# A change to a kernel

A Trainium2 kernel in raw Bass. Each change is traced through the code before it is run; then its result is given, and at the end why.

## The inputs

From the reference program:

~~~python
D_MODEL = 2048
BATCH = 1
SEQ = 256
DEPTH = 1
MIX_WIDTH = D_MODEL
ATTN_WIDTH = MIX_WIDTH // 2
SSM_WIDTH = MIX_WIDTH - ATTN_WIDTH
ATTN_HEAD_DIM = 128
ATTN_HEADS = ATTN_WIDTH // ATTN_HEAD_DIM
MOBA_BLOCK = 256
MOBA_TOPK = 3
Q_CHUNK = 32
SSM_HEAD_DIM = 64
SSM_HEADS = SSM_WIDTH // SSM_HEAD_DIM
SSM_GROUPS = 2
SSM_HEADS_PER_GROUP = SSM_HEADS // SSM_GROUPS
SSM_STATE = 128
SSM_CONV = 4
SSD_CHUNK = 128
XBC_WIDTH = SSM_WIDTH + 2 * SSM_GROUPS * SSM_STATE
IN_COLS = 3 * ATTN_WIDTH + SSM_WIDTH + XBC_WIDTH + SSM_HEADS
SPLIT_POINTS = (ATTN_WIDTH, 2 * ATTN_WIDTH, 3 * ATTN_WIDTH,
                3 * ATTN_WIDTH + SSM_WIDTH, 3 * ATTN_WIDTH + SSM_WIDTH + XBC_WIDTH)
D_FF = 5632
FFN_CONV = 3
EPS = 1e-6
N_META = 16
CONV_W = D_MODEL // 2
N_CONV_GROUPS = 16
CONV_K = 3
RWKV_W = D_MODEL // 2
HEAD_N = 64
N_RWKV_HEADS = RWKV_W // HEAD_N
DECAY_LORA = 96
AAA_LORA = 96
GATE_LORA = 256
FFN_K = 3
RMS_EPS = 1e-6
GN_EPS = 64e-5
DECAY_SCALE = math.exp(-0.5)
def setup_inputs(seed=0):
    out = dict(first_inputs(seed))
    for name, value in second_inputs(seed + 1).items():
        if name != "x":
            out[name + "_2"] = value
    return out
def setup_inputs(seed=0):
    import zlib
    import numpy as np
    out = dict(_drawn_inputs(seed))
    spreads = {}
    factors = {'q_norm_w': 8.0,
     'k_norm_w': 8.0,
     'ssm_norm_w': 3.129,
     'norm2_w': 3.046,
     'ffn_conv_b': 3.011,
     'w_decay_up_2': 126.365,
     'a_up_2': 4.12,
     'a0_2': 3.118,
     'k_k_2': 200.0,
     'k_a_2': 8.184,
     'ln_x_w_2': 200.0,
     'ln_x_b_2': 200.0,
     'meta_tokens_2': 3.142,
     'g_pre_mix_2': 4.021,
     'r_k_2': 7.415,
     'g_post_mix_2': 7.663,
     'g_pre_ffn_2': 5.379,
     'g_post_ffn_2': 7.916,
     'w0_2': 8.0}
    for name, (base, spread) in spreads.items():
        noise = np.random.default_rng([zlib.crc32(name.encode()), seed]).standard_normal(out[name].shape)
        drawn = base * np.exp(spread * noise) if base else spread * noise
        out[name] = __import__('jax').numpy.asarray(drawn.astype(out[name].dtype))
    for name, factor in factors.items():
        out[name] = (out[name] * factor).astype(out[name].dtype)
    return out
~~~

## The kernel

This version passes the check below. Parts that the changes do not touch are left out, as marked.

~~~python
import math
from contextlib import ExitStack
import concourse.bass as bass
from concourse import mybir
ALU = mybir.AluOpType
ACT = mybir.ActivationFunctionType
F32 = mybir.dt.float32
F32R = mybir.dt.float32r
AX_X = mybir.AxisListType.X
P = 128
BIG = 1.0e30
class Semaphores:
# ... lines 13 to 21 left out
    def at(self, name, again=0):
        return self.sem, again * len(self.names) + (self.start + self.names.index(name) + 1)
# ... lines 24 to 37 left out
):
# ... lines 39 to 75 left out
    S = Semaphores(nc)
    landed = [S[f"raw_landed_{j}"] for j in range(NSLOT)]
    rw_pe = [Tally(S[f"rw_tensor_{x}"], "scores l2 l2t tbt l4 l4t p2m l8 p3m ta p4m tk lp pn tv tm akv "
                                        "tr tb um step0 step1 step2") for x in range(2)]
# ... lines 80 to 94 left out
        before = int(name[1]) if what in ("sq", "add", "ss") else HI_NORMS.index(name)
# ... lines 96 to 111 left out
        at = sum(r[1] for r in rows)
# ... lines 113 to 228 left out
    for at, names in enumerate((("l2", "l2t", "l4", "l4t"), ("l8", "lp", "pn", "tt"))):
# ... lines 230 to 292 left out
        table, ends, at, want = [], [], 0, 0
# ... lines 294 to 341 left out
    with nc.Block() as block:
# ... lines 343 to 569 left out
        def _(act):
# ... lines 571 to 897 left out
            hi_group(u + 16)
            low_out(Z_B, c_a0, 8)
            def kk_square(q):
                act.wait_ge(S["kk_scaled"], 2 * q + 2)
                act.activation(scratch(q), M["kk_cur"][:], ACT.Square).then_inc(S["kk_sq"], 1)
            def kk_root(q):
                act.wait_ge(S["kk_max"], q + 1)
                act.activation(scratch(q), scratch(q), ACT.Ln).then_inc(S["kk_root"], 1)
                act.wait_ge(S["kk_root"], 2 * q + 1)
                act.activation(scratch(q), scratch(q), ACT.Exp, scale=-0.5) \
                    .then_inc(S["kk_root"], 1)
            uc = u + 20
            uo = stream.unit0["out2"]
            def decay_exp(dst, src, t, sign):
                act.activation(Z[:, dst, t], Z[:, src, t], ACT.Exp, scale=sign * DECAY) \
                    .then_inc(S["decay_exp"], 1)
            first, others = slice(0, 2), slice(2, RW)
            kk_square(0)
            act.wait_ge(S["decay_prev"], 1)
            decay_exp(Z_A, Z_A, first, -1)
            decay_exp(Z_K, Z_R, first, 1)
            decay_exp(Z_R, Z_R, first, -1)
            hi(uc, 0)
            kk_root(0)
            hi(uc + 1, 1)
            act.dma_start(M["w_low"][:], g_up_2.rearrange("(a p) n -> p a n", p=P)) \
                .then_inc(S["low_landed"], 16)
            act.wait_ge(S["decay_prev"], 2)
            decay_exp(Z_A, Z_A, others, -1)
            hi(uc + 2, 2)
            decay_exp(Z_K, Z_R, others, 1)
            hi(uc + 3, 3)
            decay_exp(Z_R, Z_R, others, -1)
            for n in range(4, BEFORE_LOOP):
                hi(uc + n, n % 4)
            now = [0]
            def until(slot):
                while now[0] < slot:
                    yield
            def gn_square(q):
                act.wait_ge(S["gn_centred"], q + 1)
                act.activation(M["t2"][:], heads(Z_A, q), ACT.Square).then_inc(S["gn_sq"], 1)
            def gn_root(q):
                act.wait_ge(S["gn_used"], q + 1)
                act.activation(M["t2"][:], M["t2"][:], ACT.Ln).then_inc(S["gn_root"], 1)
                act.wait_ge(S["gn_root"], 2 * q + 1)
                act.activation(M["t2"][:], M["t2"][:], ACT.Exp, scale=-0.5) \
                    .then_inc(S["gn_root"], 1)
            def kk_roots():
                for q in range(1, 4):
                    yield from until(K_SQUARE[q])
                    kk_square(q)
                    yield from until(K_ROOT[q])
                    kk_root(q)
            def gn_roots():
                for q in range(3):
                    yield from until(G_BEGIN[q] + 2)
                    gn_square(q)
                    yield from until(G_ROOT[q])
                    gn_root(q)
            def conv_hi(tiles):
                y = y_conv(tiles.start, tiles.stop - tiles.start)
                act.activation(MIX_HI[:, tiles], y[:, :, TC3], ACT.Copy) \
                    .then_inc(S["mix_hi"], 1)
            def first_conv_hi():
                yield from until(LAST_UNIT_0 + 1)
                act.wait_ge(S["cv_done"], 2)
                act.wait_ge(S["unit_used"], uo - 3)
                conv_hi(slice(0, 4))
            side = [kk_roots(), gn_roots(), first_conv_hi()]
            def serve():
                for n, s in HI_SLOT.items():
                    if s == now[0]:
                        hi(uc + n, n % 4)
                for steps in side:
                    next(steps, None)
                now[0] += 1
            def stage(x, i, st):
                pe_at, dve_at, done_at = rw_pe[x].at, rw_dve[x].at, S[f"rw_scalar_{x}"]
                if st == 1:
# ... lines 978 to 983 stand in the diff
                    act.wait_ge(*dve_at("p2", i))
                    act.activation(M["l4"][0:RB], four(4, 0), ACT.Copy).then_inc(done_at, 1)
                elif st == 3:
                    act.wait_ge(*dve_at("p3", i))
                    act.activation(M["l8"][0:RB], four(4, 0), ACT.Copy).then_inc(done_at, 1)
                    act.activation(M["rhs"][0:RB, :, 0:64],
                                   psum[0:RB, 4, 256:512].rearrange("p (h k) -> p h k", k=64),
                                   ACT.Copy).then_inc(done_at, 1)
                elif st == 5:
                    act.wait_ge(*dve_at("lp", i))
                    act.activation(M["pn"][0:RB], four(4, P), ACT.Copy).then_inc(done_at, 1)
                    act.activation(M["kv_tok"][0:RB, 1], psum[0:RB, 4, 256:512], ACT.Copy) \
                        .then_inc(done_at, 1)
                elif st == 6:
                    act.wait_ge(*dve_at("t", i))
                    act.activation(M["rhs"][0:RB, :, 64:P],
                                   psum[0:RB, 4, P:P + 256].rearrange("p (h k) -> p h k", k=64),
                                   ACT.Copy).then_inc(done_at, 1)
# ... lines 1002 to 1008 stand in the diff
            assert now[0] == N_SLOT
            for n, s in HI_SLOT.items():
                if s >= N_SLOT:
                    hi(uc + n, n % 4)
            act.wait_ge(S["cv_done"], 4)
            conv_hi(slice(4, 8))
            hi(uo + 4, 0)
            hi(uo + 5, 1)
            gn_square(3)
            hi(uo + 6, 2)
            hi(uo + 7, 3)
            act.wait_ge(S["gn_done"], 3)
            act.activation(MIX_HI[:, 8:14], Z[:, Z_A, 0:6, PAD + T0 - LEAD:RT], ACT.Copy) \
                .then_inc(S["mix_hi"], 1)
            hi(uo + 8, 0)
            hi(uo + 9, 1)
            gn_root(3)
            hi(uo + 10, 2)
            hi(uo + 11, 3)
            hi_group(uo + 12)
            act.wait_ge(S["gn_done"], 4)
            act.activation(MIX_HI[:, 14:16], Z[:, Z_A, 6:8, PAD + T0 - LEAD:RT], ACT.Copy) \
                .then_inc(S["mix_hi"], 1)
            go = stream.group0["out2"]
            hi_group(uo + 16)
            for d in range(8):
                if d < 7:
                    hi(uo + 20 + 2 * d, 2 * d % 4)
                    hi(uo + 21 + 2 * d, (2 * d + 1) % 4)
                if d == 1:
                    act.activation(head_par[:, 3:4], ones[:, 0:1], ACT.Sqrt) \
                        .then_inc(S["root_table"], 1)
                mixed, sq, n = M["mixed"], M["squares2"], T3
                if d % 2 == 0 and d < 6:
                    continue
                if d == 7:
                    act.wait_ge(S["last_column"], 2)
                    act.activation(sq[:, 6, 0:n], mixed[:, 14, TC3], ACT.Square) \
                        .then_inc(S["mix_sq"], 1)
                    hi(uo + 34, 2)
                    act.wait_ge(S["evicted"], go + 16)
                    act.activation(sq[:, 7, 0:n], mixed[:, 15, TC3], ACT.Square) \
                        .then_inc(S["mix_sq"], 1)
                    continue
                act.wait_ge(S["evicted"], go + 9 + d)
                if d < 6:
                    t = slice(2 * d - 2, 2 * d + 2)
                    half = sq[:, 0:4, 0:n] if d == 1 else sq[:, 4:8, 0:n]
                    if d == 5:
                        act.wait_ge(S["mix_add"], 1)
                else:
                    t = slice(2 * d, 2 * d + 2)
                    half = sq[:, 2 * d - 8:2 * d - 6, 0:n]
                    act.wait_ge(S["mix_add"], 2)
                act.activation(half, mixed[:, t, TC3], ACT.Square).then_inc(S["mix_sq"], 1)
                act.wait_ge(S["mix_sq"], (d + 1) // 2 if d < 6 else d - 2)
                for k in range(t.start, t.stop):
                    act.activation(mixed[:, k, TC3], mixed[:, k, TC3], ACT.Identity,
                                   scale=col(c_postmix + k)).then_inc(S["mix_scaled"], 1)
            act.wait_ge(*norm_at("n3", "ss", 1))
            act.wait_ge(S["root_table"], 2)
            act.activation(rstd[:, 0:T3], psum[:, 7, 0:T3], ACT.Sqrt, scale=1.0 / D,
                           bias=head_par[:, 5:6]).then_inc(S["post_norm"], 1)
            act.wait_ge(S["mix_sq"], 6)
            for k in (14, 15):
                act.activation(M["mixed"][:, k, TC3], M["mixed"][:, k, TC3], ACT.Identity,
                               scale=col(c_postmix + k)).then_inc(S["mix_scaled"], 1)
            hi(uo + 35, 3)
            u = stream.unit0["ffn2"]
            def tiles_hi(g):
                for k in range(4 * g, 4 * g + 4):
                    act.wait_ge(S["post"], 4 + g if g else k + 1)
                    act.activation(MIX_HI[:, k], resid[:, k, TC3], ACT.Identity,
                                   scale=col(c_preffn + k)).then_inc(S["norm_hi"], 1)
            def pre_square(j):
                if j >= 2:
                    act.wait_ge(S["pre_add"], j - 1)
                half = M["squares2"][:, 0:4] if j == 0 else M["squares2"][:, 4:8]
                if j == 0:
                    act.wait_ge(*norm_at("n3", "ss", 1))
# ... lines 1089 to 1108 left out
        def _(dve):
# ... lines 1110 to 1877 left out
                    yield from until(GE[f"c{q}"] + 1)
                    dve.wait_ge(S["evicted"], gc + LOOP_IN2.index(f"c{q}") + 1)
                    dve.tensor_tensor(gate_c[:, :, TCS], gate_c[:, :, TCS], over(rstd[:, TCS], 1, 2),
                                      ALU.mult).then_inc(S["cv_step"], 1)
                    yield from until(GE[f"h{q}"] + 1)
                    dve.wait_ge(S["evicted"], gc + LOOP_IN2.index(f"h{q}") + 1)
                    yield from conv_taps(q)
            def y_of(q):
                return heads(Z_A, q)[:, :, PAD:RT]
            def gn_centre(q):
                b = 2 if q < 3 else 4
                dve.wait_ge(S["gn_mean"], q + 1)
                dve.scalar_tensor_tensor(out=y_of(q), in0=psum[:, b:b + 2, 0:T2], scalar=-1.0 / 64,
                                         in1=y_of(q), op0=ALU.mult, op1=ALU.add) \
                    .then_inc(S["gn_centred"], 1)
            def gn_variance(q):
                b = 2 if q < 3 else 4
                dve.wait_ge(S["gn_ss"], q + 1)
                dve.tensor_scalar(M["t2"][:], psum[:, b:b + 2, 0:RT], 1.0 / 64, GN_EPS, ALU.mult,
                                  ALU.add).then_inc(S["gn_used"], 1)
            def gn_scale(q):
                dve.wait_ge(S["gn_root"], 2 * q + 2)
                link(dve.tensor_tensor(heads(Z_A, q), heads(Z_A, q), M["t2"][:], ALU.mult))
                yield
                for j in (2 * q, 2 * q + 1):
                    y = Z[:, Z_A, j]
                    link(dve.tensor_scalar(y, y, col(c_lnw + j), col(c_lnb + j), ALU.mult, ALU.add))
                yield
                dve.wait_ge(S["bonus_made"], q + 1)
                link(dve.tensor_tensor(y_of(q), y_of(q), bonus[:, 2 * q:2 * q + 2, PAD:RT], ALU.add))
            def gn_gate(q):
                b = 2 if q < 2 else 6
                dve.wait_ge(S["gate_made"], q + 1)
                dve.tensor_tensor(y_of(q), y_of(q), psum[:, b:b + 2, 0:T2], ALU.mult) \
                    .then_inc(S["gn_done"], 1)
            def group_norms():
                for q in range(3):
                    yield from until(G_BEGIN[q] + 1)
                    gn_centre(q)
                    yield from until(G_BEGIN[q] + 3)
                    gn_variance(q)
                    yield from until(G_ROOT[q] + 1)
                    yield from gn_scale(q)
                    yield
                    if q < 2:
                        gn_gate(q)
            def conv_lo(n, tiles):
                dve.wait_ge(S["mix_hi"], 4 + n)
                y = y_conv(tiles.start, tiles.stop - tiles.start)
                dve.tensor_tensor(MIX_LO[:, tiles], y[:, :, TC3],
                                  MIX_HI[:, tiles].bitcast(F32), ALU.subtract) \
                    .then_inc(S["mix_lo"], 1)
            def first_conv_lo():
                yield from until(LAST_UNIT_0 + 2)
                conv_lo(0, slice(0, 4))
            side = [scan_inputs(), convs(), group_norms(), first_conv_lo()]
            def serve():
                for n, s in LO_SLOT.items():
                    if s == now[0]:
                        lo(uc + n, n % 4)
                if now[0] in GROUP_END and now[0] >= PRE:
                    leave_loop(GROUP_END.index(now[0]))
                for steps in side:
                    for _ in range(3 if now[0] < PRE else 2):
                        next(steps, None)
                if now[0] in GROUP_END and now[0] < PRE:
                    leave_loop(GROUP_END.index(now[0]))
                now[0] += 1
            def stage(x, i, st):
                q, tt = 2 * (i // 3) + x, i % 3
                pe_at, own_at, done_at = rw_pe[x].at, rw_dve[x].at, S[f"rw_vector_{x}"]
                state = M[STATE[x]]
                steps = psum[:, STEP_BANK:STEP_BANK + 3]
                if st == 0:
                    if tt == 0:
                        if i:
                            dve.wait_ge(S[f"rw_end_{x}"], i)
                        dve.memset(state[:], 0.0).then_inc(S[f"rw_s_{x}"], 1)
                    dve.wait_ge(*pe_at("scores", i))
                    masked(x, "ldt", 5, AT_LT, "m_ldt", 0)
# ... lines 1958 to 1963 stand in the diff
                    dve.tensor_tensor(M["p"][0:RB], M["ldt"][0:RB], over(M["ident32"][0:RB], 1, 4),
                                      ALU.add).then_inc(done_at, 1)
                elif st == 1:
                    dve.wait_ge(*pe_at("l2t", i))
                    dve.tensor_copy(M["l2"][0:RB], four(4, 0)).then_inc(done_at, 1)
                elif st == 2:
                    dve.wait_ge(*pe_at("p2m", i))
                    dve.tensor_copy(M["l4t"][0:RB], four(4, P)).then_inc(done_at, 1)
                    dve.tensor_tensor(M["p"][0:RB], four(4, 2 * P), M["p"][0:RB], ALU.add) \
                        .then_inc(done_at, 1)
                elif st == 3:
                    dve.wait_ge(*pe_at("ta", i))
                    dve.wait_ge(*own_at("p2", i))
                    dve.tensor_tensor(M["p"][0:RB], four(4, P), M["p"][0:RB], ALU.add) \
                        .then_inc(done_at, 1)
                elif st == 4:
                    dve.wait_ge(*pe_at("tk", i))
                    dve.wait_ge(*own_at("p3", i))
                    dve.tensor_tensor(M["p"][0:RB], four(4, 0), M["p"][0:RB], ALU.add) \
                        .then_inc(done_at, 1)
                    dve.tensor_copy(M["kv_tok"][0:RB, 0], psum[0:RB, 4, P:P + 256]) \
                        .then_inc(done_at, 1)
                elif st == 5:
                    dve.wait_ge(*pe_at("tv", i))
                    dve.tensor_copy(M["lp"][0:RB], four(4, 0)).then_inc(done_at, 1)
                elif st == 6:
                    dve.wait_ge(*pe_at("akv", i))
                    dve.wait_ge(*rw_act[x].at("pn", i))
                    dve.tensor_tensor(M["tt"][0:RB], four(4, 0), M["pn"][0:RB], ALU.add) \
                        .then_inc(done_at, 1)
                elif st == 7:
                    dve.wait_ge(*pe_at("tb", i))
                    dve.tensor_copy(M["trb"][0:RB], psum[0:RB, 5, 0:AT_TB + 256]) \
                        .then_inc(done_at, 1)
                elif st == 8:
                    dve.wait_ge(*pe_at("um", i))
                    dve.tensor_tensor(
                        ru[:].rearrange("k p (c t) -> k p c t", t=RC),
                        steps[:, :, AT_RU:AT_RU + 64].rearrange("k c (p t) -> k p c t", p=2),
                        heads(Z_R, q)[:, :, RB * tt:RB * tt + RB].rearrange(
                            "k p (c t) -> k p c t", t=RC), ALU.add).then_inc(done_at, 1)
                    dve.tensor_tensor(
                        mt[:], steps[:, :, AT_MT:AT_MT + 128].rearrange("k c (p j) -> k c p j", p=2),
                        over(over(M["ident64"][:], 1, 2), 1, 3), ALU.add).then_inc(done_at, 1)
                else:
                    c = st - 9
                    dve.wait_ge(*pe_at(f"step{c}", i))
                    w = M["wc"][:, 2 * q:2 * q + 2, 3 * tt + c:3 * tt + c + 1]
                    dve.tensor_tensor(
                        state[:],
                        steps[:, c, AT_ST:AT_ST + 128].rearrange("k (p j) -> k p j", p=2),
                        w.to_broadcast([P, 2, 64]), ALU.mult).then_inc(S[f"rw_s_{x}"], 1)
                    if c == 2:
                        dve.tensor_copy(
                            heads(Z_A, q)[:, :, RB * tt:RB * tt + RB].rearrange(
                                "k p (c t) -> k p c t", t=RC),
                            steps[:, :, AT_Y:AT_Y + 64].rearrange("k c (p t) -> k p c t", p=2)) \
                            .then_inc(S[f"rw_end_{x}"], 1)
# ... lines 2022 to 2028 stand in the diff
            assert now[0] == N_SLOT
            for steps in side:
                at_once(steps)
            for n, s in LO_SLOT.items():
                if s >= N_SLOT:
                    lo(uc + n, n % 4)
            mixed = M["mixed"]
            u, g0 = stream.unit0["out2"], stream.group0["out2"]
            conv_lo(1, slice(4, 8))
            gn_centre(3)
            gn_gate(2)
            def out_half(n, next_units):
                i, b = divmod(n, 2)
                leave(u + 4 * i + 3 + b, (g0 + n) % 2, mixed[:, 2 * n:2 * n + 2, TC3], T3,
                      how="copied")
                for k in range(2):
                    lo(next_units + k, 2 * b + k)
            def mixed_lo(n, tiles):
                dve.wait_ge(S["mix_hi"], 4 + n)
                dve.tensor_tensor(MIX_LO[:, 8 + tiles.start:8 + tiles.stop],
                                  Z[:, Z_A, tiles, PAD + T0 - LEAD:RT],
                                  MIX_HI[:, 8 + tiles.start:8 + tiles.stop].bitcast(F32),
                                  ALU.subtract).then_inc(S["mix_lo"], 1)
            out_half(0, u + 4)
            out_half(1, u + 6)
            gn_variance(3)
            mixed_lo(2, slice(0, 6))
            out_half(2, u + 8)
            out_half(3, u + 10)
            at_once(gn_scale(3))
            gn_gate(3)
            out_half(4, u + 12)
            out_half(5, u + 14)
            mixed_lo(3, slice(6, 8))
            out_half(6, u + 16)
            out_half(7, u + 18)
            with dve.Fori(0, 3) as i:
                for b in range(2):
                    leave(u + 4 * i + (18 + 2 * b), (g0 + b) % 2,
                          mixed[:, bass.ds(4 * i + 2 * b, 2), TC3], T3, how="added")
                    for k in range(2):
                        lo(u + 4 * i + (20 + 2 * b + k), 2 * b + k)
            leave(u + 30, g0 % 2, mixed[:, 12:14, TC3], T3, how="added")
            lo(stream.unit0["ffn2"], 0)
            lo(stream.unit0["ffn2"] + 1, 1)
            dve.wait_ge(S["root_table"], 1)
            dve.memset(head_par[:, 5:6], EPS).then_inc(S["root_table"], 1)
            last = 2 * ((g0 + 1) % 2)
            dve.wait_ge(S["last_column"], 1)
            dve.tensor_tensor(mixed[:, 14, TC3], psum[:, last, 0:T3], mixed[:, 14, TC3], ALU.add) \
                .then_inc(S["last_column"], 1)
            dve.wait_ge(S["unit_used"], u + 32)
            dve.tensor_tensor(mixed[:, 15, TC3], psum[:, last + 1, 0:T3], mixed[:, 15, TC3],
                              ALU.add).then_inc(S["evicted"], 1)
            u = stream.unit0["ffn2"]
            lo(u + 2, 2)
            dve.wait_ge(S["post_norm"], 1)
            dve.reciprocal(rstd[:, 0:T3], rstd[:, 0:T3]).then_inc(S["post_norm"], 1)
            dve.wait_ge(S["post_norm"], 2)
            sq = M["squares2"]
            def scaled(g):
                dve.wait_ge(S["mix_scaled"], 4 * g + 4)
                m = mixed[:, 4 * g:4 * g + 4, TC3]
                link(dve.tensor_tensor(m, m, over(rstd[:, 0:T3], 1, 4), ALU.mult))
            def tile_post(k):
                dve.wait_ge(S["mix_scaled"], k + 1)
                m = mixed[:, k, TC3]
                link(dve.tensor_tensor(m, m, rstd[:, 0:T3], ALU.mult))
                dve.tensor_tensor(resid[:, k, TC3], resid[:, k, TC3], m, ALU.add) \
                    .then_inc(S["post"], 1)
            def added(g):
                t = slice(4 * g, 4 * g + 4)
                dve.tensor_tensor(resid[:, t, TC3], resid[:, t, TC3], mixed[:, t, TC3], ALU.add) \
                    .then_inc(S["post"], 1)
            def tiles_lo(g):
                norm_lo("n4", c_preffn, TC3, range(4 * g, 4 * g + 4))
            def pre_add(j):
                dve.wait_ge(S["pre_sq"], j + 1)
                if j > 1:
                    dve.wait_ge(S["pre_add"], j - 1)
# ... lines 2109 to 2138 left out
        def _(pe):
# ... lines 2140 to 2666 left out
            def early(x, i, st, j):
# ... lines 2668 to 2670 left out
                if st == 0:
# ... lines 2672 to 2694 left out
                elif st == 1:
                    pe.wait_ge(*dve_at("rkt", i))
                    if together:
                        pe.wait_ge(*rw_dve[1 - x].at("t", j))
                        pe.wait_ge(*rw_act[1 - x].at("rhs_v", j))
                    each_tile(done, M["ldt"], tile_of("ld"), 4, 0)
                    each_tile(done, M["ld"], tile_of("ldt"), 4, P)
                    turned(done, q, tt, Z_B, 7, 0)
                elif st == 2:
                    pe.wait_ge(*act_at("l2t_out", i))
                    pe.wait_ge(*dve_at("l2_out", i))
                    each_tile(done, M["l2t"], tile_of("l2"), 4, 0)
                    each_tile(done, M["l2"], tile_of("l2t"), 4, P)
                    each_tile(done, M["l2"], tile_of("p"), 4, 2 * P)
                elif st == 3:
                    pe.wait_ge(*act_at("l4_out", i))
                    pe.wait_ge(*dve_at("p2", i))
                    each_tile(done, M["l4t"], tile_of("l4"), 4, 0)
                    each_tile(done, M["l4"], tile_of("p"), 4, P)
                    turned(done, q, tt, Z_A, 4, 256)
                elif st == 4:
                    pe.wait_ge(*act_at("rhs_a", i))
                    pe.wait_ge(*dve_at("p3", i))
                    each_tile(done, M["l8"], tile_of("p"), 4, 0)
                    turned(done, q, tt, Z_K, 4, P)
                else:
                    pe.wait_ge(*dve_at("kv_k", i))
                    if tt == 0:
                        pe.wait_ge(S["v_made"], 2 * q + 2)
                    each_tile(done, M["lo"], tile_of("p"), 4, 0)
                    each_tile(done, M["p"], lambda s, h: M["ident32"][s], 4, P)
                    turned(done, q, tt, Z_V, 4, 256)
            def late(x, i, st, j):
                q, tt = 2 * (i // 3) + x, i % 3
                dve_at, act_at, done = rw_dve[x].at, rw_act[x].at, S[f"rw_tensor_{x}"]
                together = 0 <= j < 6
                if st == 6:
                    pe.wait_ge(*dve_at("lp", i))
                    pe.wait_ge(*act_at("kv_v", i))
                    each_tile(done, M["lp"], tile_of("pn"), 4, 0)
                    each_tile(done, M["akt"], lambda s, h: kv[s, 1, 64 * h:64 * h + 64], 4, P, 64)
                elif st == 7:
                    pe.wait_ge(*dve_at("t", i))
                    if together:
                        pe.wait_ge(*rw_dve[1 - x].at("rkt", j))
                    each_tile(done, M["tt"], tile_of(RBT[x]), 5, 0)
                    each_tile(done, M["tt"], lambda s, h: b_tok[s, 64 * h:64 * h + 64], 5, AT_TB, 64)
                elif st == 8:
                    pe.wait_ge(*dve_at("trb", i))
                    pe.wait_ge(*act_at("rhs_v", i))
                    if together:
                        pe.wait_ge(*rw_act[1 - x].at("b_tok", j))
                    by_head(rhs_part(0), t_rbt, AT_RU, RC, True, True)
                    by_head(rhs_part(0), t_b, AT_MT, 64, False, True).then_inc(done, 1)
                else:
                    c, state = st - 9, M[STATE[x]]
                    if c == 0:
                        pe.wait_ge(*dve_at("mt", i))
                        by_head(t_b, rhs_part(1), AT_ST, 64)
                        by_head(tok(kv, 0), tok(kv, 1), AT_ST, 64)
                    pe.wait_ge(S[f"rw_s_{x}"], 10 * (i // 3) + 1 + 3 * tt + c)
                    if c == 2:
                        by_head(rhs_part(1), t_rbt, AT_Y, RC, chunks=(1,))
                        by_head(tok(kv, 1), tile_of(RKT[x]), AT_Y, RC, chunks=(1,))
                    for p in range(2):
                        for e in range(2):
                            at = AT_Y + RC * p
                            pe.matmul(psum[halfp[e], STEP_BANK + c, at:at + RC], state[halfp[e], p],
                                      ru[halfp[e], p, RC * c:RC * c + RC], start=False, stop=True,
                                      skip_group_check=True)
                    for p in range(2):
                        for e in range(2):
                            at = AT_ST + 64 * p
                            mm = pe.matmul(psum[halfp[e], STEP_BANK + c, at:at + 64],
                                           mt[halfp[e], c, p], state[halfp[e], p], start=False,
                                           stop=True, skip_group_check=True)
                    mm.then_inc(done, 1)
                    if c == 1:
                        by_head(rhs_part(1), t_rbt, AT_Y, RC, chunks=(0, 2))
                        by_head(tok(kv, 1), tile_of(RKT[x]), AT_Y, RC, chunks=(0, 2))
            for _ in range(PRE):
                fill()
            for g in range(STAGES):
# ... lines 2778 to 2787 stand in the diff
            pe.wait_ge(S["evicted"], g0)
            pe.wait_ge(S["gn_used"], 3)
            pe.wait_ge(S["mix_lo"], 4)
            for i in range(4):
                for j in range(2):
                    for b in range(2):
                        if j == 0:
                            bank_free(g0 + 2 * i + b)
                        unit(u + 4 * i + 2 * j + b, 2 * j + b, (g0 + b) % 2, MIX_HI, MIX_LO,
                             4 * j, T3, j == 0, j == 1)
                    if i == 0 and j == 0:
                        gn_gate(2)
                        gn_mean(3)
                        pe.wait_ge(S["mix_lo"], 5)
                if i == 0:
                    gn_gate(3)
                    gn_squares(3)
            pe.wait_ge(S["mix_lo"], 7)
            with pe.Fori(0, 3) as i:
                out_units(u + 4 * i + 16, g0 + 2 * i + 8, (MIX_HI, MIX_LO), T3, 1, g0 % 2)
            half_group(u + 28, g0 + 14, 0, (MIX_HI, MIX_LO), T3, 1, g0 % 2)
            bank_free(g0 + 15)
            for c in range(2):
                for j in range(2):
                    pe.wait_ge(S["lo_done"], u + 31 + j)
                    for r in range(RK):
                        out_ = psum[:, 2 * ((g0 + 1) % 2) + c, 0:T3]
                        at = 256 * r + P * c
                        wh, wl = w_hi[:, 2 + j, at:at + P], w_lo[:, 2 + j, at:at + P]
                        k = 8 + 4 * j + r
                        xh, xl = MIX_HI[:, k], MIX_LO[:, k]
                        pe.matmul(out_, wh, xh, start=j == 0 and r == 0, stop=False)
                        pe.matmul(out_, wh, xl, start=False, stop=False)
                        mm = pe.matmul(out_, wl, xh, start=False, stop=j == 1 and r == RK - 1)
                    if c == 1:
                        mm.then_inc(S["unit_used"], 1)
                if c == 0:
                    mm.then_inc(S["last_column"], 1)
            pe.wait_ge(S["mix_add"], 4)
            pe.matmul(psum[:, 7, 0:T3], ones[:], ss_part[:, 0:T3], start=True, stop=False)
            for k in range(4, 8):
                pe.wait_ge(S["mix_sq"], max(4, k - 1))
                mm = pe.matmul(psum[:, 7, 0:T3], ones[:], M["squares2"][:, k, 0:T3], start=False,
                               stop=k == 7)
            mm.then_inc(S["norm_ss"], 1)
            for _ in range(WARM):
                pe.matmul(psum[:, 6, 0:P], ones[:], ident[:], start=True, stop=True)
            ffn("ffn2", "n4", T3, (MIX_HI, MIX_LO), True)
_INS = [
    "x", "norm1_w", "w_in", "q_norm_w", "k_norm_w", "ssm_conv_w", "ssm_conv_b", "dt_bias", "a_log",
    "d_skip", "ssm_norm_w", "w_out", "norm2_w", "w_up", "ffn_conv_w", "ffn_conv_b", "w_down",
    "meta_tokens_2", "g_pre_mix_2", "w_in_2", "conv_w_2", "mu_rwkv_2", "w_decay_up_2", "w0_2",
    "a_up_2", "a0_2", "g_up_2", "k_k_2", "k_a_2", "r_k_2", "ln_x_w_2", "ln_x_b_2", "w_out_2",
    "g_post_mix_2", "g_pre_ffn_2", "w_gate_up_2", "conv_ffn_2", "w_down_2", "g_post_ffn_2",
]
def kernel(**inputs):
    import numpy as np
    from concourse import bacc
    from concourse.bass_utils import run_bass_kernel_spmd
    nc = bacc.Bacc("TRN2", target_bir_lowering=False, num_devices=1)
    arrays, args = {}, []
    for name in _INS:
        a = np.ascontiguousarray(inputs[name])
        arrays[f"in_{name}"] = a
        args.append(nc.dram_tensor(f"in_{name}", a.shape, mybir.dt.from_np(a.dtype),
                                   kind="ExternalInput").ap())
    x = arrays["in_x"]
    out = nc.dram_tensor("out_x", x.shape, mybir.dt.from_np(x.dtype), kind="ExternalOutput").ap()
    two_blocks(nc, *args, out)
    got = run_bass_kernel_spmd(nc, [arrays], core_ids=[0])
    return got.results[0]["out_x"]
~~~

## The check

Each version is built for the chip and then run in the instruction-level simulator with its race detector on. The run must end, and the outputs must be finite and agree with the reference within bounds. A version can fail by a data race, a semaphore race, a deadlock, NaN or inf, wrong values, a read of memory that it has not written, or a refusal by the build. The simulator fills memory that was never written with NaN and refuses most reads of bytes that still belong to an earlier tile.

## Change 1, to the kernel above

~~~diff
--- before.py
+++ after.py
@@ -978,6 +978,9 @@
                     act.wait_ge(*dve_at("l2_out", i))
                     act.activation(M["l2t"][0:RB], four(4, P), ACT.Copy).then_inc(done_at, 1)
                     act.wait_ge(*pe_at("tbt", i))
+                    j = i if x else i - 1
+                    if j >= 0:
+                        act.wait_ge(*rw_pe[1 - x].at("tb", j))
                     act.activation(M["b_tok"][0:RB], psum[0:RB, 7, 0:256], ACT.Copy) \
                         .then_inc(done_at, 1)
                 elif st == 2:
@@ -1002,7 +1005,7 @@
             for _ in range(PRE):
                 serve()
             for g in range(STAGES):
-                for x in ((1, 0) if g % 12 < 6 else (0, 1)):
+                for x in ((0, 1) if g % 12 < 6 else (1, 0)):
                     if 0 <= g - 6 * x < 72:
                         stage(x, *divmod(g - 6 * x, 12))
                 serve()
@@ -1958,6 +1961,9 @@
                     masked(x, "ld", 5, AT_L, "m_ld")
                     masked(x, "lo", 5, AT_L, "m_lo")
                     masked(x, RBT[x], 5, AT_LT, "m_r", 1)
+                    j = i if x else i - 1
+                    if j >= 0:
+                        dve.wait_ge(*rw_pe[1 - x].at("akv", j))
                     masked(x, "akt", 5, AT_KA, "m_a", 0)
                     masked(x, RKT[x], 5, AT_KA, "m_r", 1)
                     dve.wait_ge(*own_at("ldt", i))
@@ -2022,7 +2028,7 @@
             for _ in range(PRE):
                 serve()
             for g in range(STAGES):
-                for x in ((1, 0) if g % 12 < 6 else (0, 1)):
+                for x in ((0, 1) if g % 12 < 6 else (1, 0)):
                     if 0 <= g - 6 * x < 72:
                         stage(x, *divmod(g - 6 * x, 12))
                 serve()
@@ -2778,10 +2784,10 @@
                 x = g // 6 % 2
                 i, st = divmod(g - 6 * x, 12)
                 j, st_late = divmod(g - 6 * (1 - x), 12)
+                if 0 <= i < 6:
+                    early(x, i, st, j)
                 if 0 <= j < 6:
                     late(1 - x, j, st_late, i)
-                if 0 <= i < 6:
-                    early(x, i, st, j)
                 fill()
             assert now[0] == N_SLOT
             u, g0 = stream.unit0["out2"], stream.group0["out2"]
~~~

### Trace

1. Hunks in order.
- ACT stage 1: before writing `M["b_tok"]` from PSUM bank 7, a wait on the other chain's `tb`, with `j = i if x else i - 1`.
- ACT loop: the pair order becomes early chain first, late chain second.
- DVE stage 0: before `masked(x, "akt", ...)`, a wait on the other chain's `akv`, with the same j.
- DVE loop: the same order swap.
- PE loop: `early(x, i, st, j)` now comes before `late(1 - x, j, st_late, i)`.

2. Which stages meet in one slot?
- g=0: x=0, i=0, st=0; j=-1, so no late call.
- g=6: x=1, i=0, st=0; the other chain has j=0, st_late=6.
- g=12: x=0, i=1, st=0; the other has j=0, st_late=6.
- g=17: x=0, i=1, st=5; the other has j=0, st_late=11.

Early st therefore always meets late st+6. The inserted j gives i for x=1 and i-1 for x=0, which matches 0 and 0 at g=6 and g=12. The last early chain is x=1, i=5, needing j=5, which exists.

3. Can the new waits form a cycle? DVE stage 0 waits for `akv` of j. PE late 6 makes it after `dve_at("lp", i)` and `act_at("kv_v", i)`, both produced by stage 5 of the previous slot. ACT stage 1 waits for `tb` of j. PE late 7 makes it after `t` (DVE stage 6, previous slot) and `rkt` (DVE stage 0, previous slot). Early 1 on PE precedes late 7 and waits for `t` and `rhs_v`, also from the previous slot. Every printed edge goes back a slot, or from PE to ACT/DVE within one, so no printed cycle exists. Early 0's waits on PE are left out.

4. What did the old order provide? With late first on PE, an early result of slot g implied that all late matmuls of slot g were done, since the Trainium skill says matmuls start and complete in program order. With early first, an early result implies only that late matmuls of slot g-1 are done. Each unshared-by-x buffer that an early consumer overwrites needs a check against late reads in the same slot.

5. The two covered buffers.
- `akt`: written by DVE stage 0, read by late 6 in the same slot; `dve.wait_ge(*rw_pe[1 - x].at("akv", j))` orders it.
- `b_tok`: written by ACT stage 1, read by late 7 in the same slot as `b_tok[s, 64 * h:64 * h + 64]`; the `tb` wait orders that.

6. `rhs` columns 0:64: written at ACT stage 3 in slot g, beside late 9. `rhs_part(0)` is read in late 8, slot g-1. ACT waits for `p3`, which follows `ta` of early 3, issued after late 8. This one remains ordered.

`kv_tok[0]`: written at DVE stage 4 beside late 10. `tok(kv, 0)` is read only at c == 0, late 9, one slot earlier; DVE waits for `tk`. Ordered.

7. `kv_tok[1]`: written at ACT stage 5 by `act.activation(M["kv_tok"][0:RB, 1], psum[0:RB, 4, 256:512], ACT.Copy)`. Its printed gate is `act.wait_ge(*dve_at("lp", i))`; `lp` waits for `tv`, made by PE early 5. In that slot the other chain is at late 11, c = 2, which runs `by_head(tok(kv, 1), tile_of(RKT[x]), AT_Y, RC, chunks=(1,))`. Is the write held until that read finishes?

Slot g=17: PE issues early(0, 1, 5), then late(1, 0, 11). `tv` is reached before late 11 is issued. DVE then copies `lp`, and ACT copies `pn` and overwrites `kv_tok[1]` for chain 0, i=1. Meanwhile late 11 may still wait on `S[f"rw_s_{x}"]` or be streaming from the old `kv_tok[1]` of chain 1, i=0. No printed wait on `step2` or anything later than `tv` stands before the ACT write. In the old order `tv` came after late 11, which closed it.

The first occurrence is g=11: early(1, 0, 5) beside late(0, 0, 11). The helper `tok` is left out; the name and the `kv[s, 1, ...]` use in late 6 indicate the same buffer.

8. Remaining places. `ru` and `mt` are written at stage 8 and read through stage 11, while the other chain writes them only six slots later. The late 8 wait on `b_tok` covers bank 7 against early 1. Whether early 0 protects bank 5 from the DVE stage 11 reads rests on left-out lines.

9. Weighing: the added waits handle `akt` and `b_tok`, but the third same-slot pair, `kv_tok[1]` at early 5 against late 11, lost its order. It recurs in every slot of that kind. The accesses are unordered on any schedule, so the race detector should report it before any wrong output is compared. No printed deadlock precedes it. Forecast: a data race between the ACT write and the PE read of `kv_tok[1]`.

Verdict before the run: it fails with a data race (chance of passing: 5 in 100).

### Result

The version failed with a data race.

~~~text
RaceCondition: Single-core race (core 0)
WRITE(kv_tok) without proper synchronization with prior op READ(kv_tok) which is PE instruction #11022, but this WRITE is only synchronized with PE instructions through #11017.
Prior Instruction I-12878 :  PE Matmult out=[dt.float32@psum_set+3392:[[4096, 64], [1, 32]]] in=[dt.float32@rkt0_set+4096:[[128, 32], [1, 32]], dt.float32@kv_tok_set+16640:[[512, 32], [1, 64]]] start_tensor_calc=False stop_tensor_calc=False tile_size=(32, 64) tile_position=(32, 0) 
Current Instruction I-2677 : ACT Activation out=[dt.float32@kv_tok_set+256:[[512, 96], [1, 256]]] in=[dt.float32@psum_set+2304:[[4096, 96], [1, 256]], 0, 1, 0] func=ActivationFunctionType.Copy  update:S[rw_scalar_1]++1
~~~

## Trying a fix

Step 7 names it: ACT #I-2677, chain 1, overwrites `kv_tok[1]`, ordered through PE #11017; late 11's `rkt0` read is #11022. ACT needs the other chain's `step2`. Likewise `lp` now precedes stage 11's bank reads, so early 0 needs `rw_end`; its own waits are left out.

~~~diff
--- before.py
+++ after.py
@@ -996,4 +996,7 @@
                     act.wait_ge(*dve_at("lp", i))
                     act.activation(M["pn"][0:RB], four(4, P), ACT.Copy).then_inc(done_at, 1)
+                    j = i if x else i - 1
+                    if j >= 0:
+                        act.wait_ge(*rw_pe[1 - x].at("step2", j))
                     act.activation(M["kv_tok"][0:RB, 1], psum[0:RB, 4, 256:512], ACT.Copy) \
                         .then_inc(done_at, 1)
@@ -2786,4 +2789,6 @@
                 j, st_late = divmod(g - 6 * (1 - x), 12)
                 if 0 <= i < 6:
+                    if st == 0 and i > 0:
+                        pe.wait_ge(S[f"rw_end_{x}"], i)
                     early(x, i, st, j)
                 if 0 <= j < 6:
~~~

`step2` follows the last `kv_tok[1]` read, and its prerequisites come from earlier slots or earlier on PE, so ACT's wait closes no cycle. The `rw_end` count is i after stage 11 of block i-1, one slot before early 0; it holds `scores` behind those reads. That wait may duplicate a left-out one, harmlessly. Left-out fill work or helpers could still hide another lost order, which is the main remaining risk. Chance of passing: 85 in 100.

The patched version passed the check.

The run confirms that the race reported on `kv_tok[1]` is gone; the patched version was not run on a chip. The `step2` wait cures it, giving up the overlap of that ACT copy with late 11. The `rw_end` hunk was never tested alone. "so early 0 needs `rw_end`" is a guess: `STEP_BANK` and early 0's own waits are left out, so this wait may be redundant.

## Why change 1 failed

A write to a buffer that both chains share has to be ordered after the completion of the last read of the old data; a wait for a result that used to come after that read is not enough once the order changes. Before the change, PE issued the late matmuls first, so `tv` also covered late 11. `step2` sits on late 11's last matmul, and the Trainium skill's TensorE page says matmuls complete in program order. Results on a chip could be wrong too (not run): the architecture page calls unsynced concurrent access to the same memory a real hazard.

The trace in hindsight. The forecast was right, and step 7 decided it.

Step 3 is false in "Every printed edge goes back a slot, or from PE to ACT/DVE within one". ACT stage 5 waits for DVE's `lp`, and ACT stage 3 for `p3`, in the same slot. The chain PE to DVE to ACT still closes no cycle.

Step 2's "always meets late st+6" fails for g=0 to 5, where no late call runs, as its own g=0 line shows.

Step 7 assumed what the left-out helper `tok` reads; the message confirms it. Step 8 left bank 5 to unseen lines. The patched version adds an `rw_end` wait there, so its pass does not tell whether those lines were enough.

To carry over. When the issue order of two interleaved chains is swapped on an engine, list every buffer both chains share that one chain overwrites while the other may still be reading it, and check that each write is ordered after that read, directly or through another wait, and not just after a result that the swap has moved ahead of the read.
